# A change to a kernel

A Trainium2 kernel in raw Bass. Each change is traced through the code before it is run; then its result is given, and at the end why.

## The inputs

From the reference program:

~~~python
D_MODEL = 1024
BATCH = 1
SEQ = 512
DEPTH = 2
GRID_W = 64
CTX_LEN = 256
N_MIXERS = 2
N_RWKV = (DEPTH + N_MIXERS - 1) // N_MIXERS
N_MLA = DEPTH // N_MIXERS
NORM_EPS = 1e-6
RWKV_HEAD = 64
RWKV_HEADS = D_MODEL // RWKV_HEAD
DECAY_LORA = 64
ICLR_LORA = 64
GN_EPS = 64e-5
N_DIR = 2
MLA_HEADS = 16
QK_NOPE = 64
QK_ROPE = 32
V_HEAD = 64
Q_LORA = 384
KV_LORA = 256
MLA_GATE = MLA_HEADS * V_HEAD
MLA_IN = Q_LORA + KV_LORA + QK_ROPE + MLA_GATE
ROPE_THETA = 10000.0
Q_BLOCK = 128
HEAD_DIM = 64
BLK = 128
WINDOW = 128
EPS = 1e-6
NEG = -1e30
N_HEADS_A = 8
N_KV_A = 2
GROUP_A = N_HEADS_A // N_KV_A
N_HEADS_B = 8
N_KV_B = 2
GROUP_B = N_HEADS_B // N_KV_B
QA_W = N_HEADS_A * HEAD_DIM
KVA_W = N_KV_A * HEAD_DIM
QB_W = N_HEADS_B * HEAD_DIM
KVB_W = N_KV_B * HEAD_DIM
IN_AB = QA_W + 2 * KVA_W + QB_W + 2 * KVB_W
AB_SPLITS = (QA_W, QA_W + KVA_W, QA_W + 2 * KVA_W, QA_W + 2 * KVA_W + QB_W, QA_W + 2 * KVA_W + QB_W + KVB_W)
MIX_AB = QA_W + QB_W
N_HEADS_C = 8
N_GROUPS = 4
def setup_inputs(seed=0):
    out = dict(first_inputs(seed))
    for name, value in second_inputs(seed + 1).items():
        if name != "x":
            out[name + "_2"] = value
    return out
def setup_inputs(seed=0):
    import zlib
    import numpy as np
    out = dict(_drawn_inputs(seed))
    spreads = {}
    factors = {'norm_g': 2.991,
     'rwkv_w1': 6.669,
     'rwkv_w2': 5.363,
     'rwkv_a0': 5.872,
     'rwkv_k_a': 2.826,
     'rwkv_lnx_g': 4.849,
     'rwkv_lnx_b': 8.0,
     'mla_q_norm_g': 8.0,
     'mla_kv_norm_g': 8.0,
     'b_mod_2': 3.394,
     'norm_mix_2': 5.014,
     'qn_a_2': 8.0,
     'kn_a_2': 8.0,
     'sink_a_2': 8.0,
     'qn_b_2': 8.0,
     'kn_b_2': 8.0,
     'qn_c_2': 7.024,
     'kn_c_2': 7.927,
     'subln_c_2': 4.755,
     'b_group_2': 8.0,
     'b_expert_2': 5.936}
    for name, (base, spread) in spreads.items():
        noise = np.random.default_rng([zlib.crc32(name.encode()), seed]).standard_normal(out[name].shape)
        drawn = base * np.exp(spread * noise) if base else spread * noise
        out[name] = __import__('jax').numpy.asarray(drawn.astype(out[name].dtype))
    for name, factor in factors.items():
        out[name] = (out[name] * factor).astype(out[name].dtype)
    return out
~~~

## The kernel

This version passes the check below. Parts that the changes do not touch are left out, as marked.

~~~python
import math
import numpy as np
import concourse.bass as bass
from concourse import mybir
F32 = mybir.dt.float32
U32 = mybir.dt.uint32
ALU = mybir.AluOpType
ACT = mybir.ActivationFunctionType
AX = mybir.AxisListType
D = 1024
TX = 512
TC = 256
T = TX + TC
KT = 8
CH = 64
SEGS = ((0, 384), (384, 384))
ARENA = 53200
SLOT = 4096
FIRST = 20224
# ... lines 20 to 49 left out
    put("over", np.tile(96.0 * (31 - np.arange(32))[None, :], (128, 1)))
# ... lines 51 to 65 left out
        C, S, Pm = np.ones((n, T)), np.zeros((n, T)), np.zeros((n, n))
# ... lines 67 to 86 left out
    def __init__(self, nc):
        self.nc, self.had = nc, {}
# ... lines 89 to 97 left out
    def __init__(self, sem, *rounds):
        self.sem = sem
        self.rounds = [{n: i for i, n in enumerate(r)} for r in rounds]
        self.base = [sum(len(r) for r in rounds[:i]) for i in range(len(rounds) + 1)]
# ... lines 102 to 106 left out
        self.nc, self.I, self.out, self.scr, self.prm = nc, I, out, scr, prm
        self.s = Sems(nc)
        self.arena, self.ps = arena, ps
        self.top = 0
        self.where = {}
        self.landed = {}
        self.X = self.take(KT, T)
# ... lines 114 to 117 left out
        self.MODS = [self.take(24, 2), self.take(24, 2), self.take(48, 2), self.take(48, 2)]
        self.cv = self.take(KT, 32)
        self.carried = arena[:, ARENA - T:ARENA]
    def take(self, *shape):
        n = int(np.prod(shape))
        ap = self.arena[:, self.top:self.top + n]
        self.top += n
        assert self.top <= ARENA, self.top
        if len(shape) == 1:
            return ap
        names = "abcd"[:len(shape)]
        return ap.rearrange(f"p ({' '.join(names)}) -> p {' '.join(names)}", **dict(zip(names, shape)))
    def C(self, name):
        return self.where[name]
# ... lines 132 to 150 left out
def mm(pe, out, pairs):
    for i, (l, r) in enumerate(pairs):
        ins = pe.matmul(out, l, r, start=(i == 0), stop=(i == len(pairs) - 1))
    return ins
def turn4(pe, bank, srcs, ident):
    for i, src in enumerate(srcs):
        ins = pe.transpose(bank[:, i * 128:(i + 1) * 128], src, ident)
    return ins
# ... lines 159 to 165 left out
        ins = pe.matmul(out[:, 2 * j:2 * j + 2], sums[:, 128 * j:128 * j + 128], fold, start=True, stop=True)
# ... lines 167 to 170 left out
    act.activation(dst, src, ACT.Ln, scale=scale, bias=K.C("eps")[:, 0:1]).then_inc(sem, 1)
    act.wait_ge(sem, done + 1)
    act.activation(dst, dst, ACT.Exp, scale=-0.5).then_inc(sem, 1)
class Sums:
    def __init__(self, K, name, SQ, rstd, n):
        self.K, self.SQ, self.rstd, self.n = K, SQ, rstd, n
        self.segs = SEGS if n == T else ((0, TX),)
        s = K.s
        self.sq, self.summed, self.rooted = s[f"{name}_sq"], s[f"{name}_summed"], s[f"{name}_rooted"]
        self.parts = KT
# ... lines 181 to 185 left out
    def pe_sum(self, pe, k):
        K, SQ = self.K, self.SQ[k % len(self.SQ)]
# ... lines 188 to 196 left out
    def __init__(self, K, name, SQ, rstd):
        super().__init__(K, name, SQ, rstd, T)
        self.parts = T // 128
# ... lines 200 to 204 left out
        K, (b, c) = self.K, divmod(t, 3)
        pe.wait_ge(self.sq, t + 1)
        mm(pe, K.ps[:, b, 128 * c:128 * c + 128], [(K.C("ones"), self.SQ[t % 2][:, k, :]) for k in range(KT)]).then_inc(self.summed, 1)
class Norm:
    def __init__(self, K, name, H, rstd, GS, g, MOD, sh, sc, sums=None, n=T, pad=0):
        self.pad = pad
        self.K, self.H, self.rstd, self.GS, self.sums = K, H, rstd, GS, sums
        self.g, self.MOD, self.sh, self.sc = g, MOD, sh, sc
        s = K.s
        self.gain, self.scaled, self.made = s[f"{name}_gain"], s[f"{name}_scaled"], s[f"{name}_made"]
        self.streams = ((0, 0, TX), (1, TX, TC)) if n == T else ((0, 0, TX),)
        self.ready = KT * len(self.streams)
# ... lines 217 to 220 left out
    def dve_gains(self, dve):
        GS, MOD = self.GS, self.MOD
# ... lines 223 to 256 left out
    def __init__(self, K, name, w, O, MOD, gate, streams, free, first=2):
        self.K, self.w, self.O, self.MOD, self.gate, self.streams = K, w, O, MOD, gate, streams
        self.done, self.added = K.s[f"{name}_out_mm"], K.s[f"{name}_out_added"]
        self.free, self.first, self.banks = free, first, 8 - first
        self.wt = [K.land(i) for i in range(2)]
        self.total = 8 * len(streams)
# ... lines 263 to 272 left out
        K, i = self.K, 0
# ... lines 274 to 292 left out
        K, i = self.K, 0
# ... lines 294 to 300 left out
    def __init__(self, K, srcs, free):
        self.K, self.srcs, self.free = K, srcs, free
        self.land = [K.land(i) for i in range(2)]
    def sp(self, sp):
        for i, (kt, n, src) in enumerate(self.srcs):
# ... lines 306 to 310 left out
        self.K, self.s = K, K.s
# ... lines 312 to 321 left out
        self.sums = Sums(K, "in", [self.LPs[0][:, k, 0:T] for k in range(KT)], self.rstd, T)
# ... lines 323 to 329 left out
    MODS = (2, 3, 0, 1)
    def over(self, e):
        s = self.s
        e.wait_ge(s["in_mm"], 68)
        e.wait_ge(s["in_evac"], 68)
        e.wait_ge(s["in_lerp"], 48)
    def sp(self, sp):
        K, s = self.K, self.s
# ... lines 338 to 354 left out
        K, s = self.K, self.s
# ... lines 356 to 401 left out
        K, s = self.K, self.s
# ... lines 403 to 424 left out
        for dst, fn in ((self.TW, ACT.Tanh), (self.TA, ACT.Copy)):
# ... lines 426 to 430 left out
        K, s = self.K, self.s
# ... lines 432 to 434 left out
        for v, at in enumerate((0, 1 + TX, 2 + T)):
# ... lines 436 to 468 left out
        K, s = self.K, self.s
# ... lines 470 to 485 left out
    def __init__(self, K):
        self.R, self.K, self.V, self.kk = (K.take(T) for _ in range(4))
class OperandSet:
    def __init__(self, K):
        self.AR, self.EM, self.LM = (K.take(4, 2, 64) for _ in range(3))
        self.BKt = K.take(2, 4, 64)
        self.Vt = K.take(4, 64)
class Recurrence:
    BEHIND = 7
    FIRST, LAST = -34, 305
# ... lines 496 to 500 left out
        self.K, self.s, self.into = K, K.s, into
        s = K.s
        self.TW, self.TA = into.TW, into.TA
        K.top = into.inner
# ... lines 505 to 520 left out
        self.O = [q.R, q.K, q.V, q.kk, K.take(T), K.take(T), *self.yf]
# ... lines 522 to 599 left out
        K, s = self.K, self.s
# ... lines 601 to 652 left out
        K, s, i = self.K, self.s, 2 * w + d
        out, into = s[f"raw{d}_out"], s[f"raw{d}_in"]
# ... lines 655 to 666 left out
        K, s = self.K, self.s
# ... lines 668 to 686 left out
        w, _, n, _, _, _ = self.chunks[c]
        sp.dma_start(kview(self.K.slots[1], KT, 512), kchunk(w, n * 512, 512)).then_inc(self.modland[c][0], 16)
    def pe(self, pe):
        K, s = self.K, self.s
        ps = K.ps
# ... lines 692 to 726 left out
    def pe_product(self, pe, d, w, piece):
        K, i = self.K, 2 * w + d
        x, bank, ident = self.sets[d][w % 3], K.ps[:, 5, :], K.C("ident")
# ... lines 730 to 783 left out
        S = self.state(d, 4 * u + ci)
# ... lines 785 to 805 left out
    def pe_heads(self, pe, t):
        K, bd = self.K, self.K.C("bd")
        if (due := self.tail_due(t)) and due[1] in (0, 4):
            m, e = due
            src = self.yf[m % 2] if e == 0 else self.tmp
# ... lines 811 to 833 left out
        K, s, ps = self.K, self.s, self.K.ps
# ... lines 835 to 896 left out
        K, s, ps = self.K, self.s, self.K.ps
# ... lines 898 to 933 left out
    def dve(self, dve):
        K, s, ps = self.K, self.s, self.K.ps
# ... lines 936 to 944 left out
        for t, d, u, b in self.beats():
# ... lines 946 to 954 left out
            if d == 1:
# ... lines 956 to 959 left out
                if (due := self.mod_due(t)) and due[1] == 1:
                    i = due[0]
                    _, _, c, MOD, bias, _ = self.chunks[i]
# ... lines 963 to 966 left out
        K, c = self.K, (ci if d == 0 else 3 - ci)
# ... lines 968 to 993 left out
        K, inm, inv = self.K, self.inm[d], self.inv[d]
# ... lines 995 to 998 left out
        K, i, m = self.K, 2 * w + d, w // 3
# ... lines 1000 to 1004 left out
        sums = self.kds[m % 3][:, tl]
# ... lines 1006 to 1032 left out
                dve.wait_ge(self.tlv.sem, self.tlv.at(m - 3, "sum"))
# ... lines 1034 to 1046 left out
        K, i = self.K, 2 * w + d
# ... lines 1048 to 1068 left out
    def dve_diag(self, dve, w, part):
# ... lines 1070 to 1078 left out
        for b in ((2, 4), (8,))[part]:
# ... lines 1080 to 1083 left out
            X = self.X16[0:64, 0:g * b * b].rearrange("p (g i j) -> p g i j", g=g, i=b)
# ... lines 1085 to 1101 left out
    def dve_heads(self, dve, t):
        K, s, ps = self.K, self.s, self.K.ps
# ... lines 1104 to 1121 left out
        if due := self.bonus_due(t):
# ... lines 1123 to 1127 left out
            elif e == 2:
                for i, (a, n) in enumerate(SEGS):
# ... lines 1130 to 1144 left out
    def over(self, e):
        s = self.s
        e.wait_ge(self.tlv.sem, self.tlv.at(7, "out"))
        e.wait_ge(s["mod_added"], 32)
        e.wait_ge(s["yb_zero"], 192)
        e.wait_ge(s["o_stored0"], 48)
        e.wait_ge(s["o_stored1"], 48)
class RwkvOut:
    def __init__(self, K, into, rec):
        self.K, self.s, self.rec = K, K.s, rec
        self.proj = OutProj(K, "rwkv", K.I["rwkv_w_out"], rec.O, K.MODS[0], 16, ((0, 0, TX), (1, TX, TC)),
                            ((rec.opm.sem, 48), (K.s["mod_sums"], 32)))
    def sp(self, sp):
        self.proj.sp(sp)
    def pe(self, pe, sums):
        self.rec.over(pe)
        pe.wait_ge(self.s["o_landed"], 96)
        self.proj.pe(pe, sums)
    def act(self, act, sums):
        self.proj.act(act, sums)
    def dve(self, dve):
# ... lines 1166 to 1327 stand in the diff
        K.place("mC", "mS", "mP")
        self.GATE = K.take(KT, TX)
        self.QC, self.KC, self.KPE = K.take(3, TX), K.take(2, T), K.take(T)
        self.rstd, GS = K.take(T), K.take(KT, 2)
        self.inner = K.top
# ... lines 1333 to 1338 stand in the diff
        self.land = [K.land(i) for i in range(4)]
        self.land_qb = [K.land(i) for i in range(2)]
    def over(self, e):
        s = self.s
        e.wait_ge(s["mla_evac"], 17)
        e.wait_ge(s["mla_lat"], 8)
        e.wait_ge(s["mla_rope_pool"], 2)
        e.wait_ge(s["ctx2_landed"], 16)
    def sp(self, sp):
        K, s = self.K, self.s
        win = K.I["mla_w_in"]
        for c, (n0, n) in enumerate(self.chunks):
            if c < 2:
                sp.wait_ge(self.before.proj.done, 8 * (c + 1))
# ... lines 1353 to 1355 left out
        for name in ("mC", "mS", "mP"):
# ... lines 1357 to 1359 left out
        sp.dma_start(K.X[:, :, TX:T], K.I["ctx_2"].rearrange("(k p) t -> p k t", p=128)).then_inc(s["ctx2_landed"], 16)
# ... lines 1361 to 1363 left out
    def groups(self):
        for m in range(3):
            yield 0, 128 * m, 128, 0, TX
        for m in range(2):
            for a, n in SEGS:
                yield 1, 128 * m, 128, a, n
        for a, n in SEGS:
# ... lines 1371 to 1374 left out
    def pe(self, pe):
        K, s, ps = self.K, self.s, self.K.ps
        groups = [(i, self.land[c] if i in (0, 3, 9, 13) else None, kview(self.slots[c], KT, self.chunks[c][1])[:, :, c0:c0 + cn], ps[0:cn, i % 5, 0:n], a, n)
                  for i, (c, c0, cn, a, n) in enumerate(self.groups())]
# ... lines 1379 to 1398 left out
    def act(self, act):
        K, s, ps = self.K, self.s, self.K.ps
        self.sums.act_root(act)
        self.norm.act_shift(act)
        for i, (c, c0, cn, a, n) in enumerate(self.groups()):
            act.wait_ge(s["mla_mm"], i + 1)
            src = ps[0:cn, i % 5, 0:n]
            if i < 3:
                act.activation(self.sq[:, i, 0:TX], src, ACT.Square).then_inc(s["mla_sq"], 1)
                act.activation(self.QC[:, i, :], src, ACT.Copy).then_inc(s["mla_evac"], 1)
            elif i < 7:
                act.activation(self.sq[:, 3 + (i - 3) // 2, a:a + n], src, ACT.Square).then_inc(s["mla_sq"], 1)
                act.activation(self.KC[:, (i - 3) // 2, a:a + n], src, ACT.Copy).then_inc(s["mla_evac"], 1)
            elif i < 9:
                act.activation(self.KPE[0:96, a:a + n], src, ACT.Copy).then_inc(s["mla_evac"], 1)
            else:
                act.activation(self.GATE[:, i - 9, :], src, ACT.Silu).then_inc(s["mla_evac"], 1)
            if i == 8:
                rq, rk = self.rstd[:, 0:TX], self.rk.rearrange("p (j n) -> p j n", j=2)
                act.wait_ge(s["mla_sums"], 1)
                act.activation(rq, ps[:, 5, 0:TX], ACT.Ln, scale=1.0 / 384, bias=K.C("eps")[:, 0:1]).then_inc(s["mla_root"], 1)
                act.wait_ge(s["mla_sums"], 3)
                act.activation(rk, ps[:, 6:8, 0:384], ACT.Ln, scale=1.0 / 256, bias=K.C("eps")[:, 0:1]).then_inc(s["mla_root"], 1)
                act.wait_ge(s["mla_root"], 2)
                act.activation(rq, rq, ACT.Exp, scale=-0.5).then_inc(s["mla_root"], 1)
                act.activation(rk, rk, ACT.Exp, scale=-0.5).then_inc(s["mla_root"], 1)
    def dve(self, dve):
        K, s, ps = self.K, self.s, self.K.ps
# ... lines 1427 to 1438 left out
        for j, (a, n) in enumerate(SEGS):
# ... lines 1440 to 1443 left out
        dve.tensor_tensor(self.KPE[0:96, :].rearrange("p (j n) -> p j n", j=2), self.KPE[0:96, :].rearrange("p (j n) -> p j n", j=2),
                          self.sq[0:96, 1:3, 0:384], ALU.add).then_inc(lat, 1)
    def pool(self, pool):
        K, s = self.K, self.s
        pool.wait_ge(s["mla_consts"], 48)
        for j, (a, n) in enumerate(SEGS):
            pool.wait_ge(s["mla_rope_mm"], j + 1)
# ... lines 1451 to 1481 stand in the diff
            pe.wait_ge(*self.freed)
# ... lines 1483 to 1488 stand in the diff
        into.over(pe)
# ... lines 1490 to 1502 stand in the diff
                    if h == 6:
                        self.pe_values(pe, 1)
                    if h % 8 == 0:
                        pe.wait_ge(*into.land_qb[h // 8])
                    qw = kview(K.slots[h // 8], 3, 768)
                    pe.wait_ge(*self.freed)
                    mm(pe, ps[0:96, 7, :], [(qw[:, k, (h % 8) * 96:(h % 8) * 96 + 96], into.QC[:, k, :]) for k in range(3)]).then_inc(self.mm, 1)
# ... lines 1510 to 1516 stand in the diff
                    pe.wait_ge(*self.freed)
                    mm(pe, ps[0:64, 7, 0:w], [(kw[:, k, h, 0:64], into.KC[:, k, a:a + w]) for k in range(2)]).then_inc(self.mm, 1)
                    self.freed = self.evac, self.evac_at(h, f"k{part - 2}")
    def act_values(self, act, c):
        for tt in range(6):
            act.wait_ge(self.mm, tt + 1 if c == 0 else self.mm_at(5, "k1") + tt + 1)
            act.activation(self.VV[:, tt, c * 512:(c + 1) * 512], self.K.ps[:, 7, :], ACT.Copy).then_inc(self.evac, 1)
    def act(self, act):
# ... lines 1525 to 1555 stand in the diff
                    dve.wait_ge(s["mlah_rope"], 2 * h + 1)
                    dve.tensor_tensor(Q, Q, self.rt[0:96, :], ALU.add).then_inc(s["mlah_rope"], 1)
# ... lines 1558 to 1599 stand in the diff
class FinalNorm:
    def __init__(self, K, heads, before):
        self.K, self.s, self.heads, self.before = K, K.s, heads, before
        K.top = heads.into.inner
        self.CQ, self.SQ = K.take(KT, TC), [[K.take(TX) for _ in range(2)] for _ in range(2)]
        self.r, self.rr, self.ms = K.take(TX), K.take(TX), K.take(T)
    def pe_context(self, pe):
        K, s = self.K, self.s
        pe.wait_ge(s["fin_ctx"], 1)
        mm(pe, K.ps[:, 2, 0:TC], [(K.C("ones"), self.CQ[:, k, :]) for k in range(KT)]).then_inc(s["fin_sums"], 1)
    def pe_sum(self, pe, k):
        K, s = self.K, self.s
        for j in range(2):
            pe.wait_ge(s["fin_sq"], 2 * k + j + 1)
            pe.matmul(K.ps[:, j, :], K.C("ones"), self.SQ[k % 2][j], start=(k == 0), stop=(k == KT - 1), skip_group_check=True
                      ).then_inc(s["fin_sums"], 1)
    def act(self, act):
        K, s = self.K, self.s
        sums, rooted = s["fin_sums"], s["fin_rooted"]
        self.heads.over(act)
        act.activation(self.CQ, K.X[:, :, TX:T], ACT.Square).then_inc(s["fin_ctx"], 1)
        for k in range(KT):
            self.before.proj.wait_tile(act, k)
            if k >= 2:
                act.wait_ge(sums, 2 * k - 1)
            act.activation(self.SQ[k % 2][0], K.X[:, k, 0:TX], ACT.Square).then_inc(s["fin_sq"], 1)
            act.activation(self.SQ[k % 2][1], K.X[:, k, 0:TX], ACT.Square, scale=K.PR("final_g")[:, k:k + 1]).then_inc(s["fin_sq"], 1)
        act.wait_ge(sums, 16)
        act.activation(self.r, K.ps[:, 0, :], ACT.Ln, scale=1.0 / D, bias=K.C("eps")[:, 0:1]).then_inc(rooted, 1)
        act.wait_ge(rooted, 1)
        act.activation(self.rr, self.r, ACT.Exp, scale=-1.0).then_inc(rooted, 1)
        act.activation(self.r, self.r, ACT.Exp, scale=-0.5).then_inc(rooted, 1)
        act.wait_ge(s["fin_ms"], 2)
        root(K, act, rooted, 3, K.carried, self.ms, 1.0 / D)
    def dve(self, dve):
        K, s = self.K, self.s
# ... lines 1636 to 1642 left out
    def over(self, e):
        e.wait_ge(self.s["fin_vec"], 8)
        e.wait_ge(self.s["fin_rooted"], 5)
class Rope:
    def __init__(self, K, name, tiles, gains, units, tables):
        self.K, self.tiles, self.gains, self.units, self.tables = K, tiles, gains, units, tables
        self.tmp = [K.take(TX) for _ in range(2)]
        self.Z = [K.take(T) for _ in range(3)]
        self.R = [K.take(2, TX) for _ in range(2)]
        s = K.s
        self.sq, self.taken, self.summed, self.rooted = s[f"{name}_sq"], s[f"{name}_taken"], s[f"{name}_ssum"], s[f"{name}_sroot"]
        self.swapped = [s[f"{name}_swapped{i}"] for i in range(3)]
        self.cos, self.sin, self.added, self.scaled = s[f"{name}_cos"], s[f"{name}_sin"], s[f"{name}_added"], s[f"{name}_sscaled"]
        self.items = [(z, a, w) for z, tile in enumerate(tiles) for a, w in (SEGS if tile.shape[1] == T else ((0, TX),))]
# ... lines 1657 to 1679 left out
        act.activation(R, R, ACT.Exp, scale=-0.5).then_inc(self.rooted, 1)
# ... lines 1681 to 1707 left out
    def over(self, e):
        e.wait_ge(self.scaled, len(self.units))
class AbIn:
    def __init__(self, K, mark, ahead):
        self.K, self.s, self.mark = K, K.s, mark
        K.top = mark
# ... lines 1714 to 1717 left out
        GS = K.take(KT, 2)
# ... lines 1719 to 1727 left out
        K, s = self.K, self.s
# ... lines 1729 to 1735 left out
        K, s, H, rope = self.K, self.s, self.norm.H, self.rope
# ... lines 1737 to 1765 left out
        K, s = self.K, self.s
# ... lines 1767 to 1797 left out
    def over(self, e):
        self.rope.over(e)
        e.wait_ge(self.s["ab_evac"], self.VALUES)
class AbHeads:
    SCALE = 64 ** -0.5
    def __init__(self, K, into):
        self.K, self.s, self.into = K, K.s, into
        K.top = into.inner
        self.P = [[K.take(T) for _ in range(2)] for _ in range(4)]
        self.PT = [[K.take(6, 128) for _ in range(2)] for _ in range(2)]
        self.small = [K.take(4, 2) for _ in range(6)]
        self.nsink = K.take(8)
        K.top = max(K.top, into.mark + FIRST)
        self.O = K.take(KT, T)
        self.rows = [(half, m, qb) for half in range(2) for m in range(4) for qb in range(6)]
        self.N = len(self.rows)
        s = K.s
        self.scored, self.turned, self.valued = s["abh_scored"], s["abh_turned"], s["abh_valued"]
        self.max, self.expd, self.normed, self.out = s["abh_max"], s["abh_exp"], s["abh_normed"], s["abh_out"]
        self.pt, self.sinks, self.sums = s["abh_pt"], s["abh_sinks"], s["abh_sums"]
        self.sink_at = [2 * sum(h == 0 for h, _, _ in self.rows[:n]) for n in range(self.N + 1)]
        self.sum_at = [sum(2 - h for h, _, _ in self.rows[:n]) for n in range(self.N + 1)]
    def window(self, n):
        qb = self.rows[n][2]
        return max(0, qb - 1), min(4, qb + 2)
    def keys(self, n):
        half, _, qb = self.rows[n]
# ... lines 1825 to 1833 left out
        return sum(w for _, w in self.keys(n))
    def banks(self, n):
        return 1 if self.total(n) <= 512 else 2
    def cut(self, n, at, w):
        part = self.total(n) // self.banks(n)
# ... lines 1839 to 1842 left out
    def masks(self, n):
        half, _, qb = self.rows[n]
        if half or qb >= 4:
            return []
        K, w = self.K, self.keys(n)[0][1]
# ... lines 1848 to 1850 left out
    def scores(self, n, c):
        b, nb = self.slot(2 * n + c), self.banks(n)
        return self.K.ps[:, b:b + nb, 0:self.total(n) // nb]
# ... lines 1854 to 1864 left out
    def pe_scores(self, pe, n):
        K, into = self.K, self.into
        half, m, qb = self.rows[n]
# ... lines 1868 to 1871 left out
        at, ins = 0, [None, None]
# ... lines 1873 to 1886 left out
    def pe_turn(self, pe, n, c):
        pe.wait_ge(self.normed, 2 * n + c + 1)
        if n or c:
            pe.wait_ge(self.pt, 2 * n + c)
        nt, h = len(self.tiles(n)), self.half(n)
        for b in range(2):
            ins = turn4(pe, self.K.ps[:, 6 + b, :], [self.P[n % 4][c][:, i * 128:(i + 1) * 128] for i in range(b * h, min(nt, b * h + h))],
                        self.K.C("ident"))
        ins.then_inc(self.turned, 1)
    def pe_value(self, pe, n):
        half, m, _ = self.rows[n]
# ... lines 1898 to 1916 left out
    def act(self, act):
        K, ps = self.K, self.K.ps
        self.into.over(act)
        act.wait_ge(self.sums, 1)
        for what, n in self.rounds(((3, "turned"), (0, "exp"))):
            half, m, _ = self.rows[n]
            if what == "exp":
                sm = self.small[n % 6]
                for c in range(2):
# ... lines 1926 to 1928 left out
                    act.activation(self.exps(n, c).rearrange("p (s n) -> p s n", s=self.banks(n)), self.scores(n, c), ACT.Exp, bias=sm[:, 0, c:c + 1],
                                   scale=self.SCALE, accum_out=sm[:, 1, c:c + 1]).then_inc(self.expd, 1)
# ... lines 1931 to 1940 left out
    def dve(self, dve):
        K = self.K
        self.into.over(dve)
        dve.tensor_scalar(self.nsink, K.PR("sink")[:, 0:8], -1.0, None, ALU.mult).then_inc(self.sums, 1)
        dve.wait_ge(self.sums, 1)
        for what, n in self.rounds(((0, "max"), (4, "out"), (1, "norm"))):
            half, m, qb = self.rows[n]
            sm = self.small[n % 6]
            if what == "max":
                for c in range(2):
                    mx = sm[:, 0, c:c + 1]
# ... lines 1952 to 1973 left out
    def over(self, e):
        e.wait_ge(self.out, self.N)
class AbOut:
    def __init__(self, K, into, heads):
        self.K, self.heads, self.reads = K, heads, into.mark + FIRST
        self.proj = OutProj(K, "ab", K.I["w_out_ab"], [heads.O[:, k, :] for k in range(KT)], K.MODS[2], 16, ((0, 0, TX), (1, TX, TC)), ((K.s["ab_mm"], 32), (K.s["ab_mm"], 32)))
# ... lines 1980 to 1988 left out
    def over(self, e):
        e.wait_ge(self.proj.added, self.proj.total)
LAM0 = 0.8 - 0.6 * math.exp(-0.3)
class CIn:
    def __init__(self, K, mark, ahead):
        self.K, self.s, self.mark = K, K.s, mark
        K.top = mark
        self.consts = ("aC", "aR")
        self.lam = K.take(8)
        self.Qs, self.Ks, self.VV = K.take(8, TX), K.take(8, T), K.take(6, D)
        self.inner = K.top
        K.place(*self.consts)
        GS = K.take(KT, 2)
# ... lines 2002 to 2011 left out
        K, s = self.K, self.s
# ... lines 2013 to 2030 left out
        K, s, H, rope = self.K, self.s, self.norm.H, self.rope
# ... lines 2032 to 2093 left out
    def over(self, e):
        self.rope.over(e)
        e.wait_ge(self.s["c_evac"], self.VALUES)
class CHeads:
    SCALE = 64 ** -0.5
    JOBS = 32
    def __init__(self, K, into):
# ... lines 2101 to 2117 left out
    def rows(self, n):
        h, qb = divmod(n, 4)
# ... lines 2120 to 2125 left out
    def pe(self, pe):
        K, ps = self.K, self.K.ps
        self.into.over(pe)
        for what, n in self.rounds(((3, "turn"), (0, "scores"), (3, "value"))):
            h, qb = divmod(n, 4)
# ... lines 2131 to 2152 left out
    def act(self, act):
        ps = self.K.ps
        self.into.over(act)
        for what, n in self.rounds(((3, "turned"), (0, "exp"), (4, "square"))):
# ... lines 2157 to 2161 left out
            elif what == "exp":
                sm = self.small[n % 8]
                for c in range(2):
# ... lines 2165 to 2167 left out
                    act.activation(self.P[n % 4][c].rearrange("p (s n) -> p s n", n=384), self.scores_at(n, c), ACT.Exp, bias=sm[:, c:c + 1],
                                   scale=self.SCALE, accum_out=sm[:, 2 + c:3 + c]).then_inc(self.expd, 1)
# ... lines 2170 to 2196 left out
    def over(self, e):
        e.wait_ge(self.squared, self.JOBS)
class COut:
    def __init__(self, K, into, heads):
        self.K, self.s, self.into, self.heads = K, K.s, into, heads
        self.reads = into.mark + FIRST
        self.O = K.take(KT, TX)
        free = (K.s["c_mm"], 36)
        self.proj = OutProj(K, "c", K.I["w_out_c"], [self.O[:, k, :] for k in range(KT)], K.MODS[3], 16, ((0, 0, TX),), (free, free))
# ... lines 2206 to 2242 left out
    def over(self, e):
        e.wait_ge(self.proj.added, self.proj.total)
# ... lines 2245 to 2273 left out
    def over(self, e):
        e.wait_ge(self.y, self.n)
        e.wait_ge(self.y0, 3 * self.n)
        e.wait_ge(self.y1, self.n)
        for i in range(2):
            e.wait_ge(self.stored[i], 16 * ((self.n + 1 - i) // 2))
# ... lines 2280 to 2328 left out
    def act_turned(self, act, i):
        act.wait_ge(self.turned, 2 * i + 2)
        if i >= 2:
            act.wait_ge(self.ab, i - 1)
        act.activation(self.moe.HT[i % 2][:, 4:8, :], self.K.ps[:, 5, 0:4 * ROWS].rearrange("p (k t) -> p k t", k=4), ACT.Copy).then_inc(self.ht1, 1)
# ... lines 2334 to 2361 left out
    def dve_turned(self, dve, i):
        dve.wait_ge(self.turned, 2 * i + 1)
        if i >= 2:
            dve.wait_ge(self.ab, i - 1)
        dve.tensor_copy(self.moe.HT[i % 2][:, 0:4, :], self.K.ps[:, 4, 0:4 * ROWS].rearrange("p (k t) -> p k t", k=4)).then_inc(self.ht0, 1)
# ... lines 2367 to 2397 left out
    def __init__(self, K, moe, tag):
        super().__init__(K, moe, tag, range(32))
        self.lands = [K.land((q - 4) % RING) for q in range(len(self.order))]
# ... lines 2401 to 2412 left out
    def __init__(self, K, moe, tag):
        super().__init__(K, moe, tag, range(32, moe.NB))
        self.sems = [K.s[f"{tag}_w{i}"] for i in range(RING)]
# ... lines 2416 to 2429 left out
    def __init__(self, sem):
        self.sem, self.n = sem, 0
# ... lines 2432 to 2434 left out
class Moe:
    def __init__(self, K, mark, layer, heads, before, slot_free):
# ... lines 2437 to 2470 left out
        H = K.take(KT, T)
# ... lines 2472 to 2504 left out
    def over(self, e):
        e.wait_ge(self.added, 8 * self.tiles)
# ... lines 2507 to 2521 left out
    def pe_turn(self, pe, first, last):
        for i in range(2 * first, 2 * last):
            tt, c = divmod(i, 2)
            if i >= 4:
                pe.wait_ge(self.hevac, i - 3)
            turn4(pe, self.hbank(i), [self.norm.H[:, k, tt * 128:(tt + 1) * 128] for k in range(4 * c, 4 * c + 4)], self.K.C("ident")
                  ).then_inc(self.hturned, 1)
# ... lines 2529 to 2763 left out
def program(nc, I, out, scr, prm):
    with nc.sbuf_tensor("arena", [128, ARENA], F32) as arena, nc.psum_tensor("ps", [128, 8, 512], F32) as ps:
# ... lines 2766 to 3001 left out
~~~

## The check

Each version is built for the chip and then run in the instruction-level simulator with its race detector on. The run must end, and the outputs must be finite and agree with the reference within bounds. A version can fail by a data race, a semaphore race, a deadlock, NaN or inf, wrong values, a read of memory that it has not written, or a refusal by the build. The simulator fills memory that was never written with NaN and refuses most reads of bytes that still belong to an earlier tile.

## Change 1, to the kernel above

~~~diff
--- before.py
+++ after.py
@@ -1166,162 +1166,6 @@
         self.proj.dve(dve)
     def over(self, e):
         e.wait_ge(self.proj.added, self.proj.total)
-class Heads:
-    def __init__(self, K, name, jobs, width, scale, value_banks):
-        self.K, self.jobs, self.scale, self.value_banks = K, jobs, scale, value_banks
-        s = K.s
-        self.P = [K.take(T) for _ in range(4)]
-        self.PT = [K.take(6, 128) for _ in range(2)]
-        self.small = [K.take(8) for _ in range(12)]
-        self.width = width
-        self.scored, self.turned, self.valued = s[f"{name}_scored"], s[f"{name}_turned"], s[f"{name}_valued"]
-        self.max, self.expd, self.sums, self.out = s[f"{name}_max"], s[f"{name}_exp"], s[f"{name}_sums"], s[f"{name}_out"]
-        self.pt0, self.pt1 = s[f"{name}_pt0"], s[f"{name}_pt1"]
-        self.max_at, self.exp_at, self.sums_at = [0], [0], [0]
-        for q, k, segs, masks, sink, v, kts, dst in jobs:
-            copies = len(self.pieces(segs, masks)) if masks is not None else 0
-            self.max_at.append(self.max_at[-1] + copies + (2 if sink is None else 3))
-            self.exp_at.append(self.exp_at[-1] + (1 if sink is None else 2))
-            self.sums_at.append(self.sums_at[-1] + (1 if sink is None else 2))
-    @staticmethod
-    def pieces(segs, masks):
-        found, o = [], 0
-        for j, (a, w) in enumerate(segs):
-            c = 0
-            while c < w:
-                d = 128
-                mk = masks.get((j, c))
-                while mk is None and c + d < w and (j, c + d) not in masks:
-                    d += 128
-                found.append((j, c, o, d, mk))
-                o += d
-                c += d
-        return found
-    def view(self, n):
-        _, _, segs, masks, _, _, _, _ = self.jobs[n]
-        P, nk = self.P[n % 4], sum(w for _, w in segs)
-        if masks is not None:
-            return P[:, 0:nk], P[:, 0:nk], nk
-        w = segs[0][1]
-        sl = 2 * (n % 2)
-        return self.K.ps[:, sl:sl + len(segs), 0:w], P[:, 0:nk].rearrange("p (s n) -> p s n", n=w), nk
-    def halves(self, n):
-        nt = sum(w for _, w in self.jobs[n][2]) // 128
-        return (0, (nt + 1) // 2), ((nt + 1) // 2, nt)
-    def pe_scores(self, pe, n):
-        q, k, segs, _, _, _, _, _ = self.jobs[n]
-        if n >= 2:
-            pe.wait_ge(self.expd, self.exp_at[n - 1])
-        for j, (a, w) in enumerate(segs):
-            ins = mm(pe, self.K.ps[:, 2 * (n % 2) + j, 0:w], [(q, k[:, a:a + w])])
-        ins.then_inc(self.scored, 1)
-    def pe_turn(self, pe, n):
-        K, P = self.K, self.P[n % 4]
-        pe.wait_ge(self.expd, self.exp_at[n + 1])
-        for h, (c0, c1) in enumerate(self.halves(n)):
-            if n:
-                pe.wait_ge((self.pt0, self.pt1)[h], n)
-            turn4(pe, K.ps[:, 4 + h, :], [P[:, c * 128:(c + 1) * 128] for c in range(c0, c1)], K.C("ident")).then_inc(self.turned, 1)
-    def pe_value(self, pe, n):
-        _, _, _, _, _, v, kts, dst = self.jobs[n]
-        nb = len(self.value_banks)
-        pe.wait_ge(self.pt0, n + 1)
-        pe.wait_ge(self.pt1, n + 1)
-        if n >= nb:
-            pe.wait_ge(self.out, n - nb + 1)
-        mm(pe, self.K.ps[:, self.value_banks[n % nb], 0:self.width], [(self.PT[n % 2][:, c, :], v[:, kt, :]) for c, kt in enumerate(kts)]
-           ).then_inc(self.valued, 1)
-    def act_turned(self, act, n):
-        c0, c1 = self.halves(n)[1]
-        act.wait_ge(self.turned, 2 * n + 2)
-        if n >= 2:
-            act.wait_ge(self.valued, n - 1)
-        act.activation(self.PT[n % 2][:, c0:c1, :], self.K.ps[:, 5, 0:(c1 - c0) * 128].rearrange("p (c t) -> p c t", t=128), ACT.Copy
-                       ).then_inc(self.pt1, 1)
-    def act_exp(self, act, n):
-        _, _, _, _, sink, _, _, _ = self.jobs[n]
-        src, dst, _ = self.view(n)
-        sm = self.small[n % 12]
-        act.wait_ge(self.max, self.max_at[n + 1])
-        if n >= 4:
-            act.wait_ge(self.turned, 2 * (n - 4) + 2)
-        act.activation(dst, src, ACT.Exp, bias=sm[:, 0:1], scale=self.scale, accum_out=sm[:, 1:2]).then_inc(self.expd, 1)
-        if sink is not None:
-            act.activation(sm[:, 2:3], sm[:, 0:1], ACT.Exp, bias=sink).then_inc(self.expd, 1)
-    def dve_max(self, dve, n):
-        _, _, segs, masks, sink, _, _, _ = self.jobs[n]
-        src, _, _ = self.view(n)
-        mx, at = self.small[n % 12][:, 0:1], self.max_at[n]
-        dve.wait_ge(self.scored, n + 1)
-        if masks is not None:
-            if n >= 4:
-                dve.wait_ge(self.turned, 2 * (n - 4) + 2)
-            for j, c, o, d, mk in self.pieces(segs, masks):
-                ps, at = self.K.ps[:, 2 * (n % 2) + j, c:c + d], at + 1
-                if mk is None:
-                    dve.tensor_copy(src[:, o:o + d], ps).then_inc(self.max, 1)
-                else:
-                    dve.tensor_tensor(src[:, o:o + d], ps, mk, ALU.add).then_inc(self.max, 1)
-            dve.wait_ge(self.max, at)
-        if n >= 12:
-            dve.wait_ge(self.sums, self.sums_at[n - 11])
-        dve.tensor_reduce(mx, src, AX.XY if masks is None else AX.X, ALU.max).then_inc(self.max, 1)
-        dve.wait_ge(self.max, at + 1)
-        if sink is None:
-            dve.tensor_scalar(mx, mx, -self.scale, None, ALU.mult).then_inc(self.max, 1)
-        else:
-            dve.tensor_scalar(mx, mx, self.scale, sink, ALU.mult, ALU.max).then_inc(self.max, 1)
-            dve.wait_ge(self.max, at + 2)
-            dve.tensor_scalar(mx, mx, -1.0, None, ALU.mult).then_inc(self.max, 1)
-    def dve_sums(self, dve, n):
-        sink, sm = self.jobs[n][4], self.small[n % 12]
-        dve.wait_ge(self.expd, self.exp_at[n + 1])
-        if sink is not None:
-            dve.tensor_tensor(sm[:, 1:2], sm[:, 1:2], sm[:, 2:3], ALU.add).then_inc(self.sums, 1)
-            dve.wait_ge(self.sums, self.sums_at[n] + 1)
-        dve.reciprocal(sm[:, 1:2], sm[:, 1:2]).then_inc(self.sums, 1)
-    def dve_out(self, dve, n):
-        nb = len(self.value_banks)
-        dve.wait_ge(self.valued, n + 1)
-        dve.wait_ge(self.sums, self.sums_at[n + 1])
-        dve.tensor_scalar(self.jobs[n][7], self.K.ps[:, self.value_banks[n % nb], 0:self.width], self.small[n % 12][:, 1:2], None, ALU.mult
-                          ).then_inc(self.out, 1)
-    def dve_turned(self, dve, n):
-        c0, c1 = self.halves(n)[0]
-        dve.wait_ge(self.turned, 2 * n + 1)
-        if n >= 2:
-            dve.wait_ge(self.valued, n - 1)
-        dve.tensor_copy(self.PT[n % 2][:, c0:c1, :], self.K.ps[:, 4, 0:(c1 - c0) * 128].rearrange("p (c t) -> p c t", t=128)
-                        ).then_inc(self.pt0, 1)
-    def pe_round(self, pe, n):
-        N = len(self.jobs)
-        if 0 <= n < N:
-            self.pe_scores(pe, n)
-        if 0 <= n - 2 < N:
-            self.pe_value(pe, n - 2)
-        if 0 <= n - 1 < N:
-            self.pe_turn(pe, n - 1)
-    def act_round(self, act, n):
-        N = len(self.jobs)
-        if 0 <= n - 1 < N:
-            self.act_turned(act, n - 1)
-        if 0 <= n < N:
-            self.act_exp(act, n)
-    def dve_round(self, dve, n):
-        N = len(self.jobs)
-        if 0 <= n < N:
-            self.dve_max(dve, n)
-        if 0 <= n - 1 < N:
-            self.dve_sums(dve, n - 1)
-        if 0 <= n - 2 < N:
-            self.dve_out(dve, n - 2)
-        if 0 <= n - 1 < N:
-            self.dve_turned(dve, n - 1)
-    def over(self, e):
-        N = len(self.jobs)
-        e.wait_ge(self.out, N)
-        e.wait_ge(self.pt1, N)
-        e.wait_ge(self.sums, self.sums_at[N])
 class MlaIn:
     def __init__(self, K, before):
         self.K, self.s, self.before = K, K.s, before
@@ -1333,6 +1177,7 @@
         self.slots = [*K.slots, K.take(SLOT), K.take(SLOT)]
         self.H = K.take(KT, T)
         self.sq, self.rk, self.kw = K.take(5, T), K.take(T), K.take(SLOT)
+        self.end = K.top
         self.sums = Sums(K, "mlan", [self.sq[:, k, :] for k in range(2)], self.rstd, T)
         self.norm = Norm(K, "mlan", self.H, self.rstd, GS, K.PR("norm_g1"), K.MODS[1], 0, 8, self.sums)
         self.chunks = [(0, 384), (384, 288), (672, 512), (1184, 512)]
@@ -1451,31 +1296,39 @@
             pool.tensor_tensor(self.KPE[0:96, a:a + n], self.KPE[0:96, a:a + n], K.C("mC")[0:96, a:a + n], ALU.mult
                                ).then_inc(s["mla_rope_pool"], 1)
 class MlaHeads:
+    SCALE = 1.0 / math.sqrt(96)
+    N = 64
+    FIRST, LAST = -9, 68
     def __init__(self, K, into):
         self.K, self.s, self.into = K, K.s, into
         K.top = into.inner
-        self.VV, self.OT = K.take(6, D), K.take(4, D)
-        self.Qs, self.Ks = [K.take(TX) for _ in range(2)], [K.take(T) for _ in range(2)]
+        self.VV, self.O = K.take(6, D), K.take(KT, TX)
+        self.Qs, self.Ks = [K.take(TX) for _ in range(4)], [K.take(T) for _ in range(4)]
         self.rt = K.take(TX)
-        jobs = []
-        for h in range(16):
-            for qb in range(4):
-                jobs.append((self.Qs[h % 2][0:96, qb * 128:(qb + 1) * 128], self.Ks[h % 2][0:96, :], SEGS, None, None,
-                             self.VV[:, :, 64 * h:64 * h + 64], range(6), self.OT[:, qb, 64 * h:64 * h + 64]))
-        self.heads = Heads(K, "mla", jobs, 64, 1.0 / math.sqrt(96), (6,))
+        self.P = [K.take(T) for _ in range(4)]
+        K.top = max(K.top, into.end)
+        self.PT = [K.take(6, 128) for _ in range(2)]
+        self.small = [K.take(4) for _ in range(8)]
         s = K.s
         self.mm, self.evac = s["mlah_mm"], s["mlah_evac"]
-        self.O = None
+        self.scored, self.turned, self.valued = s["mlah_scored"], s["mlah_turned"], s["mlah_valued"]
+        self.max, self.expd, self.sums, self.normed = s["mlah_max"], s["mlah_exp"], s["mlah_sums"], s["mlah_normed"]
+        self.pt, self.out = s["mlah_pt"], s["mlah_out"]
     def mm_at(self, h, what):
         return 6 + 4 * h + (6 if h >= 6 else 0) + ("q", "rope", "k0", "k1").index(what) + 1
     def evac_at(self, h, what):
         return 6 + 3 * h + (6 if h >= 6 else 0) + ("q", "k0", "k1").index(what) + 1
     @staticmethod
     def due(n):
-        h, part = divmod(n + 5, 4)
+        h, part = divmod(n + 9, 4)
         return (h, part) if 0 <= h < 16 else None
+    @staticmethod
+    def job(n):
+        return 2 * (n // 8) + n % 2, n % 8 // 2
+    def scores(self, n):
+        return self.K.ps[:, 2 * (n % 2):2 * (n % 2) + 2, 0:384]
     def over(self, e):
-        self.heads.over(e)
+        e.wait_ge(self.out, self.N // 2)
     def pe_values(self, pe, c):
         kw = self.into.kw.rearrange("p (k h n) -> p k h n", k=2, h=16)
         for tt in range(6):
@@ -1483,6 +1336,30 @@
             mm(pe, self.K.ps[:, 7, :], [(self.into.KC[:, k, tt * 128:(tt + 1) * 128], kw[:, k, 8 * c:8 * c + 8, 64:128]) for k in range(2)]
                ).then_inc(self.mm, 1)
             self.freed = self.evac, (tt + 1 if c == 0 else self.evac_at(5, "k1") + tt + 1)
+    def pe_scores(self, pe, n):
+        h, qb = self.job(n)
+        if n >= 2:
+            pe.wait_ge(self.expd, n - 1)
+        for j, (a, w) in enumerate(SEGS):
+            ins = mm(pe, self.K.ps[:, 2 * (n % 2) + j, 0:w], [(self.Qs[h % 4][0:96, qb * 128:(qb + 1) * 128], self.Ks[h % 4][0:96, a:a + w])])
+        ins.then_inc(self.scored, 1)
+    def pe_turn(self, pe, n):
+        pe.wait_ge(self.normed, n + 1)
+        if n:
+            pe.wait_ge(self.pt, n)
+        for b in range(2):
+            ins = turn4(pe, self.K.ps[:, 4 + b, :], [self.P[n % 4][:, i * 128:(i + 1) * 128] for i in range(3 * b, 3 * b + 3)], self.K.C("ident"))
+        ins.then_inc(self.turned, 1)
+    def pe_value(self, pe, p):
+        pe.wait_ge(self.pt, 2 * p + 2)
+        if p:
+            pe.wait_ge(self.out, p)
+        for t in range(6):
+            for c in range(2):
+                h, _ = self.job(2 * p + c)
+                ins = pe.matmul(self.K.ps[64 * c:64 * c + 64, 6, 0:128], self.VV[:, t, 64 * h:64 * h + 64], self.PT[c][:, t, :], start=(t == 0),
+                                stop=(t == 5), skip_group_check=True)
+        ins.then_inc(self.valued, 1)
     def pe(self, pe):
         K, s, into, ps = self.K, self.s, self.into, self.K.ps
         kw = self.into.kw.rearrange("p (k h n) -> p k h n", k=2, h=16)
@@ -1490,13 +1367,18 @@
         pe.wait_ge(s["kvb_landed"], 16)
         self.freed = s["kvb_landed"], 16
         self.pe_values(pe, 0)
-        for n in range(-5, 66):
-            if 0 <= n < 64 and n % 4 == 0:
-                h = n // 4
-                pe.wait_ge(self.evac, self.evac_at(h, "k1"))
-                pe.wait_ge(s["mlah_rope"], 2 * h + 2)
-                pe.wait_ge(s["mlah_pool"], 2 * h + 2)
-            self.heads.pe_round(pe, n)
+        for n in range(self.FIRST, self.LAST):
+            if 0 <= n < self.N:
+                if n % 8 == 0:
+                    h = n // 4 + 1
+                    pe.wait_ge(self.evac, self.evac_at(h, "k1"))
+                    pe.wait_ge(s["mlah_rope"], 2 * h + 2)
+                    pe.wait_ge(s["mlah_pool"], 2 * h + 2)
+                self.pe_scores(pe, n)
+            if n >= 5 and n % 2:
+                self.pe_value(pe, (n - 5) // 2)
+            if 0 <= n - 3 < self.N:
+                self.pe_turn(pe, n - 3)
             if due := self.due(n):
                 h, part = due
                 if part == 0:
@@ -1510,7 +1392,7 @@
                     self.freed = self.evac, self.evac_at(h, "q")
                 elif part == 1:
                     pe.wait_ge(*self.freed)
-                    mm(pe, ps[0:96, 7, :], [(K.C("mP")[0:96, :], self.Qs[h % 2][0:96, :])]).then_inc(self.mm, 1)
+                    mm(pe, ps[0:96, 7, :], [(K.C("mP")[0:96, :], self.Qs[h % 4][0:96, :])]).then_inc(self.mm, 1)
                     self.freed = s["mlah_rope"], 2 * h + 1
                 else:
                     a, w = SEGS[part - 2]
@@ -1525,31 +1407,65 @@
         ps = self.K.ps
         self.into.over(act)
         self.act_values(act, 0)
-        for n in range(-5, 66):
-            self.heads.act_round(act, n)
+        for n in range(self.FIRST, self.LAST):
+            j = n - 3
+            if 0 <= j < self.N:
+                act.wait_ge(self.turned, j + 1)
+                if j >= 2:
+                    act.wait_ge(self.valued, j // 2)
+                act.activation(self.PT[j % 2].rearrange("p (b i) t -> p b (i t)", b=2), ps[:, 4:6, 0:384], ACT.Copy).then_inc(self.pt, 1)
+            if 0 <= n < self.N:
+                sm = self.small[n % 8]
+                act.wait_ge(self.max, 2 * n + 2)
+                if n >= 4:
+                    act.wait_ge(self.turned, n - 3)
+                act.activation(self.P[n % 4].rearrange("p (s n) -> p s n", s=2), self.scores(n), ACT.Exp, bias=sm[:, 0:1], scale=self.SCALE,
+                               accum_out=sm[:, 1:2]).then_inc(self.expd, 1)
             if due := self.due(n):
                 h, part = due
                 if part == 0:
                     if h == 6:
                         self.act_values(act, 1)
                     act.wait_ge(self.mm, self.mm_at(h, "q"))
-                    if h >= 2:
-                        act.wait_ge(self.heads.scored, 4 * h - 4)
-                    act.activation(self.Qs[h % 2][0:96, :], ps[0:96, 7, :], ACT.Copy).then_inc(self.evac, 1)
+                    if h >= 4:
+                        act.wait_ge(self.scored, 8 * (h // 2 - 1))
+                    act.activation(self.Qs[h % 4][0:96, :], ps[0:96, 7, :], ACT.Copy).then_inc(self.evac, 1)
                 elif part >= 2:
                     a, w = SEGS[part - 2]
                     act.wait_ge(self.mm, self.mm_at(h, f"k{part - 2}"))
-                    act.activation(self.Ks[h % 2][0:64, a:a + w], ps[0:64, 7, 0:w], ACT.Copy).then_inc(self.evac, 1)
+                    act.activation(self.Ks[h % 4][0:64, a:a + w], ps[0:64, 7, 0:w], ACT.Copy).then_inc(self.evac, 1)
     def dve(self, dve):
         K, s, ps = self.K, self.s, self.K.ps
         self.into.over(dve)
-        for n in range(-5, 66):
-            self.heads.dve_round(dve, n)
+        for n in range(self.FIRST, self.LAST):
+            if 0 <= n < self.N:
+                mx = self.small[n % 8][:, 0:1]
+                dve.wait_ge(self.scored, n + 1)
+                if n >= 8:
+                    dve.wait_ge(self.normed, n - 7)
+                dve.tensor_reduce(mx, self.scores(n), AX.XY, ALU.max).then_inc(self.max, 1)
+                dve.wait_ge(self.max, 2 * n + 1)
+                dve.tensor_scalar(mx, mx, -self.SCALE, None, ALU.mult).then_inc(self.max, 1)
+            j = n - 1
+            if 0 <= j < self.N:
+                sm, P = self.small[j % 8], self.P[j % 4]
+                dve.wait_ge(self.expd, j + 1)
+                dve.reciprocal(sm[:, 2:3], sm[:, 1:2]).then_inc(self.sums, 1)
+                dve.wait_ge(self.sums, j + 1)
+                dve.tensor_scalar(P, P, sm[:, 2:3], None, ALU.mult).then_inc(self.normed, 1)
+            if n >= 5 and n % 2:
+                p = (n - 5) // 2
+                h, qb = self.job(2 * p)
+                at = self.O[:, h // 2, 128 * qb:128 * qb + 128]
+                dve.wait_ge(self.valued, p + 1)
+                dve.tensor_tensor(at, ps[:, 6, 0:128], self.into.GATE[:, h // 2, 128 * qb:128 * qb + 128], ALU.mult).then_inc(self.out, 1)
             if due := self.due(n):
                 h, part = due
-                Q = self.Qs[h % 2][0:96, :]
+                Q = self.Qs[h % 4][0:96, :]
                 if part == 1:
                     dve.wait_ge(self.mm, self.mm_at(h, "rope"))
+                    if h:
+                        dve.wait_ge(s["mlah_rope"], 2 * h)
                     dve.tensor_tensor(self.rt[0:96, :], ps[0:96, 7, :], K.C("mS")[0:96, 0:TX], ALU.mult).then_inc(s["mlah_rope"], 1)
                 elif part == 2:
                     dve.wait_ge(s["mlah_pool"], 2 * h + 1)
@@ -1558,42 +1474,28 @@
     def pool(self, pool):
         K, s = self.K, self.s
         self.into.over(pool)
-        for n in range(-5, 66):
+        for n in range(self.FIRST, self.LAST):
             if (due := self.due(n)) and due[1] == 1:
                 h = due[0]
-                Q = self.Qs[h % 2][0:96, :]
+                Q = self.Qs[h % 4][0:96, :]
                 pool.wait_ge(self.mm, self.mm_at(h, "rope"))
                 if h:
                     pool.wait_ge(s["mlah_pool"], 2 * h)
                 pool.tensor_tensor(Q, Q, K.C("mC")[0:96, 0:TX], ALU.mult).then_inc(s["mlah_pool"], 1)
                 pool.wait_ge(s["mlah_pool"], 2 * h + 1)
-                pool.tensor_copy(self.Ks[h % 2][64:96, :], self.into.KPE[64:96, :]).then_inc(s["mlah_pool"], 1)
+                pool.tensor_copy(self.Ks[h % 4][64:96, :], self.into.KPE[64:96, :]).then_inc(s["mlah_pool"], 1)
 class MlaOut:
     def __init__(self, K, into, heads):
         self.K, self.s, self.into, self.heads = K, K.s, into, heads
-        self.O = K.take(KT, TX)
-        self.proj = OutProj(K, "mla", K.I["mla_w_out"], [self.O[:, k, :] for k in range(KT)], K.MODS[1], 16, ((0, 0, TX),),
+        self.proj = OutProj(K, "mla", K.I["mla_w_out"], [heads.O[:, k, :] for k in range(KT)], K.MODS[1], 16, ((0, 0, TX),),
                             ((heads.mm, heads.mm_at(7, "q")), (heads.mm, heads.mm_at(15, "q"))), first=3)
     def sp(self, sp):
         self.proj.sp(sp)
     def pe(self, pe, fin):
-        K, s = self.K, self.s
         self.heads.over(pe)
-        for i in range(8):
-            qb, c = divmod(i, 2)
-            turn4(pe, K.ps[:, i, :], [self.heads.OT[:, qb, m * 128:(m + 1) * 128] for m in range(4 * c, 4 * c + 4)], K.C("ident")
-                  ).then_inc(s["mla_chan"], 1)
-        pe.wait_ge(s["mla_gated"], 8)
         fin.pe_context(pe)
         self.proj.pe(pe, fin)
     def dve(self, dve):
-        K, s = self.K, self.s
-        for i in range(8):
-            qb, c = divmod(i, 2)
-            at = slice(4 * c, 4 * c + 4), slice(qb * 128, (qb + 1) * 128)
-            dve.wait_ge(s["mla_chan"], i + 1)
-            dve.tensor_tensor(self.O[:, at[0], at[1]], K.ps[:, i, :].rearrange("p (k t) -> p k t", k=4), self.into.GATE[:, at[0], at[1]],
-                              ALU.mult).then_inc(s["mla_gated"], 1)
         self.proj.dve(dve)
     def over(self, e):
         e.wait_ge(self.proj.added, self.proj.total)
~~~

### Trace

1. The hunks in order.
 - `Heads` and its semaphores (`mla_scored`, `mla_pt0` and so on) go.
 - `MlaIn` records `self.end = K.top` after `kw`.
 - `MlaHeads.__init__` takes `VV`, `O`, four `Qs`, four `Ks`, `rt`, four `P`; then `K.top = max(K.top, into.end)`, two `PT`, eight `small`; nine `mlah_*` semaphores. `due` starts at round -9, `job` pairs heads, and `over` waits `out` 32.
 - New `pe_scores` (banks 0-3), `pe_turn` (4, 5), `pe_value` (6, in two partition halves).
 - The `pe`, `act`, `dve` and `pool` loops run rounds -9 to 67, with `h % 4` for Q and K.
 - `MlaOut` loses its transposes and gating, with `mla_chan` and `mla_gated`, and projects `heads.O`.

2. Layout, in floats from `into.inner`. `MlaIn`: two slots 0-8192, `H` to 14336, `sq` to 18176, `rk` to 18944, `kw` to 23040 = `end`. `MlaHeads`: `VV` to 6144, `O` to 10240, `Qs` to 12288, `Ks` to 15360, `rt` to 15872, `P` to 18944. Does `P` reach `kw`, which PE reads until head 15? It stops exactly at 18944. `PT` runs 23040-24576 and `small` to 24608, clear of `kw`. The growth over 23040 is 1568 floats (6272 bytes); the base of `inner` depends on left-out constant sizes, so the total cannot be formed.

3. Are the overlaid buffers dead? `P[3]` is exactly `rk`, and `Ks` lies on `H` and `sq`. ACT, DVE and POOL run `into.over` first: `mla_evac` 17 follows all projections reading `H`; `mla_lat` 8 covers DVE's latent work, whose printed last instruction reads `sq` and takes an increment on `lat`. `rk`'s reader sits in left-out lines, but three Q tiles, two K tiles, two rope products and one add fit the count of 8. Nothing printed contradicts it.

4. Head mapping. n=0 gives head 0 block 0; n=1 head 1 block 0; n=7 head 1 block 3; n=8 head 2 block 0; n=63 head 15 block 3. Pair p uses `PT[c]` for job 2p+c, which matches `PT[j % 2]`. Output partitions 64c with `O[:, h // 2, ...]` put channel 64h+d at partition 64(h%2)+d of tile h//2, the layout that `GATE` and the projection use. Transpose tiles 0-2 land in bank 4 and 3-5 in bank 5; the `(b i)` copy restores key order 0-5, matching `VV[:, t, ...]`. Values agree.

5. `pe_value` interleaves two groups in bank 6 with `start=(t == 0)`. Does the second start erase the first group's bits? The Trainium skill (PSUM page) says the clear covers the bank times the 32-partition quadrants written, and groups in different quadrants are independent. Partitions 0-63 and 64-127 share no quadrant. Both use all 128 contraction rows, so they are column tiles, not row tiles; output start 64 is a legal column position. The DVE product then has one PSUM input, and an SBUF output.

6. Supply of Q and K. Head 0 runs at n=-9..-6, head 1 at -5..-2, head 2 at -1..2, head 3 at 3..6, head 15 at 51..54. At n=8 PE computes h=3 and waits its `k1`, rope 8 and pool 8, all produced by rounds up to 6; counters are cumulative, so head 2 is covered. At n=56 h=15. Each pair is complete before its first score.

7. Are `Qs[0]` and `Ks[0]` overwritten early? Head 4 starts at n=7. ACT waits `scored` 8·(4//2-1)=8, jobs 0-7, and PE issues job 7's scores before this projection. Head 6 at n=15 waits 16. POOL's later write to `Ks` waits the rope matmul, which PE issues after `evac` for Q, itself after ACT's `scored` wait. The chain closes. `rt` is guarded by the added wait `2 * h` on `mlah_rope`.

8. Reuse inside jobs.
 - Scores n wait `expd` n-1, so exp n-2 has freed the banks, and that exp followed the max.
 - Exp n waits `turned` n-3, so turn n-4 has read `P[n % 4]`.
 - Max n waits `normed` n-7, so job n-8 has finished with `small`, its reciprocal included.
 - Turn n waits `normed` n+1, so DVE's in-place scaling is done, and `pt` n, so banks 4 and 5 are copied.
 - Copy j waits `valued` j//2: for j=2 that is 1, pair 0; for j=63 it is 31, pair 30.
 - Value p waits `pt` 2p+2 and `out` p.
 All exact. The in-place `mx` and the reciprocal each have a DVE self-wait between producer and reader.

9. Does a cycle arise? At round 5 PE does scores 5 (exp 3), value 0 (`pt` 2, copied in ACT round 4), then turn 2 (`normed` 3, DVE round 3). ACT round 5 waits `turned` 3 and `valued` 1, both from PE round 5, and then max 5, which needs only scores 5. DVE round 5 waits `expd` 5 (ACT round 4) and `valued` 1. No engine waits on a later round. At round 15 six second-half value matmuls alternate with ACT's evacuations after ACT's exp 15; DVE does not depend on them for max 15. At the end turn 63 is in round 66 and value 31 in round 67, where `out` becomes 32. ACT copies job 63 in round 66.

10. Bank 7 and `VV`. Q, rope, k0 and k1 are serialised by `freed`: `evac`, then `mlah_rope` 2h+1, then `evac`. `VV` for heads 8-15 is written at round 15, and PE waits those evacuations before head 6's Q matmul, long before job 32.

11. Tail. The removed `mla_gated` wait protected `O` and banks 0-7. Now `heads.over(pe)` waits `out` 32: DVE's last product follows `expd` 64, and PE already waited `pt` 64 and head 15's k1. So the banks are idle and `O` is complete. `FinalNorm` takes 2048+2048+512+512+768=5888 floats at `inner`, under `VV`'s 6144, so it does not reach `O`; its first write, by ACT, comes after `out` 32, when `VV` is read out. The weight slots still wait `mm_at(7, "q")` and `mm_at(15, "q")`, unchanged.

12. Names. `Heads` has no other printed user: `AbHeads` and `CHeads` have their own classes. Nine semaphores replace eleven, and none of the new names matches the printed `mlah_mm`, `mlah_evac`, `mlah_rope`, `mlah_pool`. Whether a prefetch in the left-out program lines lands on `O`'s new place, or uses a removed name, cannot be settled.

13. No fault follows from the printed lines. The riskiest new access is the interleaved accumulation in bank 6, closed by the quadrant rule and by `pe.wait_ge(self.out, p)`; next is `P[3]` ending at `kw`, closed by the sum in step 2. What remains is arena space and unseen prefetches. The forecast is a pass.

Verdict before the run: it passes the check (chance of passing: 84 in 100).

### Result

The version passed the check. It also gave the right result on a Trainium2 chip.

## Why change 1 passed

A near version failed with a data race:

~~~text
RaceCondition: Single-core race (core 0)
WRITE(arena) without proper synchronization with prior op READ(arena) which is DVE instruction #1982, but this WRITE is only synchronized with DVE instructions through #1981.
Prior Instruction I-20053 : DVE TensorTensor wait:S[mlah_rope]>=1 out=[dt.float32@arena_set+36320:[[53200, 96], [1, 512]]] in=[dt.float32@arena_set+36320:[[53200, 96], [1, 512]], dt.float32@arena_set+41440:[[53200, 96], [1, 512]]] op=AluOpType.add  update:S[mlah_rope]++1
[cut]
~~~

From that version to this one:

~~~diff
--- before.py
+++ after.py
@@ -1465,4 +1465,6 @@
                 if part == 1:
                     dve.wait_ge(self.mm, self.mm_at(h, "rope"))
+                    if h:
+                        dve.wait_ge(s["mlah_rope"], 2 * h)
                     dve.tensor_tensor(self.rt[0:96, :], ps[0:96, 7, :], K.C("mS")[0:96, 0:TX], ALU.mult).then_inc(s["mlah_rope"], 1)
                 elif part == 2:
~~~

The place that broke in the near version was the single `self.rt`, rewritten by every head's sine product and read by that head's rotary add before the next head rewrites it.

In the old loop head 1's product came at n=0, after `dve_max` waited `scored`. PE had raised `scored` only after `pe.wait_ge(s["mlah_rope"], 2 * h + 2)`, so head 0's add was complete.

The new schedule puts head 1's product at n=-4, before any score exists. Its other wait, `self.mm_at(h, "rope")`, only carries PE's earlier `freed` value `mlah_rope` 1: head 0's product, not its add.

The near version's message fits exactly. I-20053 waits `S[mlah_rope]>=1`, so it is head 0's add. Its second input at 41440 lies 5120 floats past `Qs[0]` at 36320: four `Qs` (2048) plus four `Ks` (3072), which is `rt`. The message does not name the WRITE. The two added lines gate only the product into `rt`, and head 1's is the first after that add, ordered through #1981 (head 0's product) but not #1982.

`dve.wait_ge(s["mlah_rope"], 2 * h)` makes head 1 wait for 2, so that add has finished.

The deciding rule, from the message and the two added lines together, is that the race detector wants a wait even between two DVE instructions when, as here, the later one overwrites what the earlier one reads. The Trainium skill measures a stale same-engine read after write; of this write after read it does not say.

The trace in hindsight. The forecast was right. Step 7 decided it, in one sentence: "`rt` is guarded by the added wait `2 * h` on `mlah_rope`". It did not say that the old `scored` chain had covered this; step 13 ranked bank 6 and `P[3]` above it.

No step that the forecast rests on proved false. Step 12's "Nine semaphores replace eleven" is one off: the eleven include `mla_sums`, which `MlaIn.act` still waits on, so ten names leave the printed code.

Step 3's count of 8 latent operations rested on left-out lines. Step 12 left prefetches and removed names open; the pass settles both for this check. Step 2's open space total also closes: `Qs[0]` at 36320 is `inner` + 10240, so `inner` is 26080 and the new top 50688, below `carried` at 52432.

To carry over. When a schedule starts work earlier so that it no longer follows a cross-engine wait, list each single scratch buffer and find which wait still orders its next write after its last read, on the same engine too.
